# A change to a kernel

A Trainium2 kernel in raw Bass for eight cores. Each change is traced through the code before it is run; then its result is given, and at the end why.

## The inputs

From the reference program:

~~~python
D_MODEL = 1024
BATCH = 8
SEQ = 2048
DEPTH = 1
DEC_BATCH = 128
DEC_SEQ = 8
D_MIX = D_MODEL
D_SSD = D_MIX // 2
SSD_HEAD_DIM = 64
N_SSD_HEADS = D_SSD // SSD_HEAD_DIM
SSD_STATE = 128
SSD_GROUPS = 2
CONV_W = 4
CONV_DIM = D_SSD + 2 * SSD_GROUPS * SSD_STATE
SSD_CHUNK = 64
D_GLA = D_MIX - D_SSD
N_GLA_HEADS = 4
GLA_DV = D_GLA // N_GLA_HEADS
GLA_DK = GLA_DV // 2
GLA_RANK = 16
GLA_GATE_NORMALIZER = 16.0
GLA_CHUNK = 64
D_FF = 2816
EPS = 1e-6
SSD_SPLITS = (D_SSD, CONV_DIM, N_SSD_HEADS)
GLA_SPLITS = (N_GLA_HEADS * GLA_DK, N_GLA_HEADS * GLA_DK, D_GLA, D_GLA, GLA_RANK)
IN_COLS = sum(SSD_SPLITS) + sum(GLA_SPLITS)
def setup_inputs(seed: int = 0) -> dict:
    key = jax.random.key(seed)
    ks = jax.random.split(key, 32)
    nrm = jax.random.normal
    f32 = jnp.float32
    x_prompt = nrm(ks[0], (BATCH, SEQ, D_MODEL), f32)
    x_sample = nrm(ks[1], (DEC_BATCH, DEC_SEQ, D_MODEL), f32)
    state_ssd = 0.3 * nrm(ks[2], (DEPTH, DEC_BATCH, N_SSD_HEADS, SSD_HEAD_DIM, SSD_STATE), f32)
    state_conv = nrm(ks[3], (DEPTH, DEC_BATCH, CONV_W - 1, CONV_DIM), f32)
    state_gla = 0.3 * nrm(ks[4], (DEPTH, DEC_BATCH, N_GLA_HEADS, GLA_DK, GLA_DV), f32)
    g_ffn1 = 1.0 + 0.05 * nrm(ks[5], (DEPTH, D_MODEL), f32)
    w_ffn1_in = nrm(ks[6], (DEPTH, D_MODEL, 2 * D_FF), f32) * D_MODEL ** -0.5
    w_ffn1_out = nrm(ks[7], (DEPTH, D_FF, D_MODEL), f32) * D_FF ** -0.5
    g_mix = 1.0 + 0.05 * nrm(ks[8], (DEPTH, D_MODEL), f32)
    w_in = nrm(ks[9], (DEPTH, D_MODEL, IN_COLS), f32) * D_MODEL ** -0.5
    conv_w = nrm(ks[10], (DEPTH, CONV_W, CONV_DIM), f32) * CONV_W ** -0.5
    conv_b = 0.02 * nrm(ks[11], (DEPTH, CONV_DIM), f32)
    dt0 = jnp.exp(jax.random.uniform(ks[12], (DEPTH, N_SSD_HEADS), f32, np.log(1e-3), np.log(1e-1)))
    dt_bias = dt0 + jnp.log(-jnp.expm1(-dt0))
    a_log = jnp.log(jax.random.uniform(ks[13], (DEPTH, N_SSD_HEADS), f32, 1.0, 16.0))
    d_skip = 1.0 + 0.1 * nrm(ks[14], (DEPTH, N_SSD_HEADS), f32)
    g_ssd_norm = 1.0 + 0.05 * nrm(ks[15], (DEPTH, D_SSD), f32)
    w_gk2 = nrm(ks[16], (DEPTH, GLA_RANK, N_GLA_HEADS * GLA_DK), f32) * GLA_RANK ** -0.5
    b_gk = 0.1 * nrm(ks[17], (DEPTH, N_GLA_HEADS * GLA_DK), f32)
    g_gla_norm = 1.0 + 0.05 * nrm(ks[18], (DEPTH, GLA_DV), f32)
    w_out = nrm(ks[19], (DEPTH, D_MIX, D_MODEL), f32) * D_MIX ** -0.5
    g_ffn2 = 1.0 + 0.05 * nrm(ks[20], (DEPTH, D_MODEL), f32)
    w_ffn2_in = nrm(ks[21], (DEPTH, D_MODEL, 2 * D_FF), f32) * D_MODEL ** -0.5
    w_ffn2_out = nrm(ks[22], (DEPTH, D_FF, D_MODEL), f32) * D_FF ** -0.5
    g_final = 1.0 + 0.05 * nrm(ks[23], (D_MODEL,), f32)
    return {'x_prompt': x_prompt, 'x_sample': x_sample, 'state_ssd': state_ssd,
            'state_conv': state_conv, 'state_gla': state_gla, 'g_ffn1': g_ffn1,
            'w_ffn1_in': w_ffn1_in, 'w_ffn1_out': w_ffn1_out, 'g_mix': g_mix, 'w_in': w_in,
            'conv_w': conv_w, 'conv_b': conv_b, 'dt_bias': dt_bias, 'a_log': a_log,
            'd_skip': d_skip, 'g_ssd_norm': g_ssd_norm, 'w_gk2': w_gk2, 'b_gk': b_gk,
            'g_gla_norm': g_gla_norm, 'w_out': w_out, 'g_ffn2': g_ffn2,
            'w_ffn2_in': w_ffn2_in, 'w_ffn2_out': w_ffn2_out, 'g_final': g_final}
~~~

## The kernel

This version passes the check below. Parts that the changes do not touch are left out, as marked.

~~~python
import numpy as np
import concourse.bass as bass
import concourse.mybir as mybir
from contextlib import ExitStack
from concourse.bass_utils import run_bass_kernel_spmd
F32 = mybir.dt.float32
BF16 = mybir.dt.bfloat16
AF = mybir.ActivationFunctionType
ALU = mybir.AluOpType
NCORES = 8
D = 1024
KC = 8
# ... lines 13 to 17 left out
NT = NCH * 128
# ... lines 19 to 25 left out
PV_G1, PV_GM, PV_G2, PV_GF = 0, 8, 16, 24
# ... lines 27 to 34 left out
NPV = 738
# ... lines 36 to 58 left out
def make_pvec(inp):
    pv = np.zeros((128, NPV), np.float32)
# ... lines 61 to 123 left out
        self.e, self.sem, self.seen = e, sem, {}
    def wait_ge(self, name, value):
        if value > self.seen.get(name, 0):
            self.seen[name] = value
            self.e.wait_ge(self.sem[name], value)
NR = 6
# ... lines 130 to 136 stand in the diff
BASE = [0, 1152]
CHUNKS = [list(range(0, 9)), list(range(9, 17))]
def tile_chunks(h, ti):
    t0, n = TILES[h][ti]
    return list(range(t0 // 128, (t0 + n) // 128))
# ... lines 142 to 149 left out
def norm(j, h, ti):
    return [("NS", j, h, ti), ("N1", j, h, ti)] + [("N2", j, h, ti, kc) for kc in range(8)]
def ahead(units, nrm, gap):
    if not nrm:
        return units
    return nrm[:1] + units[:gap - 1] + weave(units[gap - 1:], nrm[1:])
# ... lines 156 to 162 stand in the diff
    nt = NTILE[h]
    out, m0 = [], 0
    for g, G in enumerate(GROUPS):
# ... lines 166 to 184 left out
def proj_units(h, norms, nxt):
    nt = NTILE[h]
    out = []
    for ti in range(nt):
        v = [("TM", h, "v", c) for c in tile_chunks(h, ti)]
        q = [("QK", h, b, ti) for b in range(2)]
        part = [("GD", h, ti)] + v[:2] + [("GK", h, ti, 0), ("GK", h, ti, 1)] + v[2:]
# ... lines 192 to 198 stand in the diff
    xb = [(cc, ti) for cc in range(8) for ti in range(nt)]
    zg = [("TM", h, w, c) for w in "zg" for c in CHUNKS[h]]
    late = [u for u in zg if nxt and u[3] >= 4]
    other = [("QK", h, b, ti) for b in (2, 3) for ti in range(nt)] + [u for u in zg if u not in late]
    done = 0
    n = len(xb)
    for k in range(n + 3):
        if k == 0:
            out.append(("XH", h) + xb[0])
        if k < n:
            out += [("XB", h) + xb[k], ("XT", h) + xb[k] + (0,)]
        if 2 <= k < n + 2:
            out.append(("XT", h) + xb[k - 2] + (2,))
        if 1 <= k < n + 1:
            out.append(("XT", h) + xb[k - 1] + (1,))
        if k + 1 < n and xb[k + 1][1] == 0:
# ... lines 215 to 224 stand in the diff
        if k >= n:
            out += late[:1]
# ... lines 227 to 235 stand in the diff
    s.append([("SQb", 15), ("LDv", 1)])
    s.append([("y0", 0), ("LDxc", 1)])
    s.append([("tz", 0), ("o4a", 0), ("LDz", 1)])
    s.append([("ssq", 0), ("o4b", 0)])
    s.append([("mty", 0), ("mtg", 0), ("LDg", 1)])
    s.append([("mix", 0), ("zero", 1)])
    return s
# ... lines 243 to 253 stand in the diff
        cs = chunk_slots(p, ps[i + 1] if i + 1 < len(ps) else None)
        for k, steps in enumerate(cs):
            at = start + i * offset + k
            while len(slots) <= at:
                slots.append([])
            slots[at] = slots[at] + steps
# ... lines 260 to 273 left out
def merge(units, slots):
# ... lines 275 to 282 left out
    for s in slots[k:]:
        out += s
    return out
SPACING, SOON = 9000, 16
def make_order():
    nA, nB = NTILE
# ... lines 289 to 295 stand in the diff
    k = pu.index(("XH", 1, 0, 0))
    o += merge(u + pu[:k], rec_slots(0, 8)) + pu[k:]
    o += [("LD" + w, CHUNKS[1][0]) for w in ("a", "qkb", "xc", "z", "v", "g")]
    o += wo_units(0, lambda ti: norm(2, 0, ti))
    u = ffn_units(1, 0, lambda ti: norm(2, 0, nA - 1) if ti == 0 else [], none)
# ... lines 301 to 305 left out
    for ti in range(nA):
# ... lines 307 to 327 left out
class Plan:
    def __init__(self, order):
        self.order, self.at = [], {}
        self.bank_rel = []
        self.slots, self.slot_rel = [], []
        self.xready, self.xn, self.xfree, self.gready, self.gfree = {}, {}, {}, {}, {}
# ... lines 334 to 340 stand in the diff
        slot_of, first_use, last_use = {}, {}, {}
        self.kinds = {}
        xread = [0] * 9
        gread = 0
        rread = ("dv", 0)
        y1pe = 0
        hdv = {}
        def take(i, kind, ring, until):
            b = ring[turn[kind] % len(ring)]
            turn[kind] += 1
            if b in (0, 1, 2) and u[0] not in ("Y2",) and u[1] == 1 and b not in self.states:
                self.states[b] = last[b]
                last[b] = None
                i["states"] = i.get("states", []) + [b]
            i.setdefault(kind, []).append((b, last.get(b)))
            if kind == "ob":
                self.stores[b] += 1
                if u[0] in ("QK", "GA", "XF", "TM", "AT"):
                    self.kinds[(u[1], "a" if u[0] == "AT" else "qkb" if u[0] in ("QK", "GA") else "xc" if u[0] == "XF" else u[2])] = list(self.stores)
                until = ("ob%s" % b, 16 * self.stores[b])
            last[b] = until
# ... lines 362 to 369 left out
        for u in order:
# ... lines 371 to 390 left out
            elif k == "N2":
                j, h, ti, kc = u[1:]
                i["rs"] = self.at[("N1", j, h, ti)]["ac"] + 2
                i["sq"] = self.at[("N1", j, h, ti)]["pe"] + 1
                i["xfree"] = max(xread[b] for b in cols_of(h, ti))
                c["dv"] += 1
                rread = ("dv", c["dv"])
                self.xn.setdefault((j, h, ti), []).append(c["dv"])
# ... lines 399 to 407 stand in the diff
                i["gfree"] = gread
                base = f * FSLOTS
                src = base + m + 4 * g
# ... lines 411 to 445 left out
                ti = u[3] if k in ("XB", "QK") else u[2] if k == "GD" else [t for t in range(NTILE[h]) if u[3] in tile_chunks(h, t)][0]
# ... lines 447 to 520 left out
            elif k == "DE":
                i["du"] = self.dt_ready[CHUNKS[u[1]][0]]
                self.bank_rel.append(("ac", c["ac"] + (5 if u[1] == 0 else 4)))
                c["pe"] += 1
                c["ac"] += 5 if u[1] == 0 else 4
                for ch in CHUNKS[u[1]]:
# ... lines 527 to 538 stand in the diff
                self.slot_rel[s] = c["pe"]
                last_use[s] = u
                first_use.setdefault(s, u)
        self.order = spread(self.order, self.slots, first_use, last_use)
        self.total = c
def build():
    nc = bass.Bass("TRN2", target_bir_lowering=False)
    P = Plan(make_order())
# ... lines 547 to 573 left out
    with es:
        def sb(name, cols, dt=F32):
            return es.enter_context(nc.sbuf_tensor("b_" + name, [128, cols], dt))[:]
        def v3(ap, a):
            return ap.rearrange("p (a b) -> p a b", a=a)
        xT = v3(sb("x", 8 * NT), 8)
# ... lines 580 to 586 left out
        pv = sb("pv", NPV)
# ... lines 588 to 603 left out
        rstd = sb("rstd", 512)
        buf = [sb("buf%d" % i, 512) for i in range(NOB)]
        xg = gTroom[:, 0:4608].bitcast(F32).rearrange("p (j t) -> p j t", j=2)
        gd = gTroom[:, 4608:6912].bitcast(F32)
# ... lines 608 to 610 left out
        xc = v3(sb("xc", 1024, BF16), 8)
        qkb = sb("qkb", 768).rearrange("p (w b t) -> p w b t", w=3, b=2)
        zs = sb("zs", 512)
        gs = sb("gs", 512)
        vt = sb("vt", 512, BF16)
        dtT = v3(sb("dtT", NCH * 8), NCH)
        E3 = v3(sb("E3", NCH * 24), NCH)
# ... lines 618 to 624 stand in the diff
        decv = v3(dec, 8)
        xs = sb("xs", 512, BF16)
        Bt = sb("Bt", 256, BF16)
# ... lines 628 to 648 left out
        S = [carve(512, F32), carve(512, F32), ST] + buf[0:2]
# ... lines 650 to 669 left out
        sem = {n: es.enter_context(nc.semaphore("s_" + n)) for n in names}
# ... lines 671 to 674 left out
        def xtile(h, ti):
            t0, n = TILES[h][ti]
            return t0, n, slice(t0, t0 + n), slice(t0 - BASE[h], t0 - BASE[h] + n)
        def rowpos(h, ti):
            t0 = TILES[h][ti][0]
# ... lines 680 to 689 left out
        with nc.Block() as block:
            @block.tensor
            def _(e):
                at = Waiter(e, sem)
                def mm(out, lhsT, rhs, start=True, stop=True):
                    return e.matmul(out, lhsT=lhsT, rhs=rhs, start=start, stop=stop)
# ... lines 696 to 708 left out
                def N1(i, j, h, ti):
                    t0, n, gsl, xsl = xtile(h, ti)
                    at.wait_ge("onesb", 1)
                    sums(i, (lambda kc: sqm[:, kc, 0:n]) if (j, h) == (0, 1) else (lambda kc: X[:, kc, xsl]), n)
                def Y1(i, h, ti):
                    n = xtile(h, ti)[1]
                    sums(i, lambda kc: sqm[:, kc, 0:n], n)
                def FA(i, f, h, g, m, ti):
                    t0, n, gsl, xsl = xtile(h, ti)
# ... lines 718 to 724 left out
                def FB(i, f, h, g, dc, ti):
                    t0, n, gsl, xsl = xtile(h, ti)
# ... lines 727 to 734 left out
                def fm(i, h, blk, ti, rows, w, step, c0):
                    t0, n, gsl, xsl = xtile(h, ti)
# ... lines 737 to 741 left out
                def GD(i, h, ti):
                    fm(i, h, 0, ti, 40, weights(i["slot"]), 40, 0)
                def XB(i, h, cc, ti):
                    fm(i, h, cc, ti, 128, weights(i["slot"]), 128, (cc % 2) * 1024)
                def QK(i, h, blk, ti):
                    fm(i, h, blk, ti, 128, weights(i["slot"]), 128, (blk % 2) * 1024)
                def GK(i, h, ti, j):
                    t0, n, gsl, xsl = xtile(h, ti)
                    at.wait_ge("wgk", 16)
                    at.wait_ge("ac", i["gd"])
                    mm(bank(i["pe"])[:, 0:n], wgk2[0:16, j * 128:j * 128 + 128], gd[0:16, xsl]).then_inc(sem["pe"], 1)
                def DT(i, h):
                    b = bank(i["pe"])
                    at.wait_ge("ac", i["gd"])
# ... lines 756 to 759 left out
                def DE(i, h):
                    cs = CHUNKS[h]
                    n = len(cs)
                    b = bank(i["pe"])
                    at.wait_ge("dv", i["du"])
                    for k, m in enumerate((TRI, UU, OO)):
# ... lines 766 to 774 stand in the diff
                def AT(i, h, c):
                    b = bank(i["pe"])
                    at.wait_ge("dv", i["du"])
                    for k, ch_ in enumerate(CHUNKS[h][c:c + 4]):
                        x = mm(b[0:8, 128 * k:128 * k + 128], dtA[:, c + k, :], TRI[min(ch_, 1)])
                    x.then_inc(sem["pe"], 1)
                def TM(i, h, w, c):
# ... lines 782 to 789 left out
                def WO(i, h, dc, ti):
                    t0, n, gsl, xsl = xtile(h, ti)
# ... lines 792 to 794 left out
                    at.wait_ge("mix", cs[-1] + 1)
                    c0 = cs[0] - CHUNKS[h][0]
                    for kc in range(8):
# ... lines 798 to 810 stand in the diff
                        x = e.transpose(R3b[:, cc * 128:cc * 128 + 128], xc[:, cc, :], identb)
                    x.then_inc(sem["xsm"], 1)
                def yin(p, b):
# ... lines 814 to 833 left out
                def att(p):
# ... lines 835 to 845 left out
                def om(p):
# ... lines 847 to 854 left out
                    x.then_inc(sem["om"], 1)
# ... lines 856 to 861 left out
                def mix(p):
# ... lines 863 to 870 left out
                def om0(p):
# ... lines 872 to 875 left out
                def SQb(q):
# ... lines 877 to 897 left out
                    for h in range(4):
                        x = mm(Rk[2][64 * (h % 2):64 * (h % 2) + 64, (h // 2) * 128:(h // 2) * 128 + 128],
                               km[i][:, h * 64:h * 64 + 64], vt[:, h * 128:h * 128 + 128])
                    x.then_inc(sem["sgu"], 1)
                def y0(p):
# ... lines 903 to 909 stand in the diff
                    elif u[0] in rec:
                        rec[u[0]](*u[1:])
            @block.scalar
            def _(e):
                at = Waiter(e, sem)
                def act(out, in_, func, **kw):
                    return e.activation(out=out, in_=in_, func=func, **kw)
                def squares(i, h, ti, dst):
                    t0, n, gsl, xsl = xtile(h, ti)
                    for kc in range(8):
                        at.wait_ge("xk%d" % kc if (h, ti) == (0, 0) else xsem[(h, min(ti, NTILE[h] - 1))], 16)
                        at.wait_ge("dv", i["xr"][kc])
                        act(dst(kc), xT[:, kc, gsl], AF.Square).then_inc(sem["ac"], 1)
                def NS(i, j, h, ti):
                    t0, n, gsl, xsl = xtile(h, ti)
# ... lines 925 to 927 left out
                    else:
                        at.wait_ge("pe", i["xfree"])
                        squares(i, h, ti, lambda kc: X[:, kc, xsl])
                def YS(i, h, ti):
                    n = xtile(h, ti)[1]
# ... lines 933 to 938 stand in the diff
                    at.wait_ge(*i["rstd"])
                    at.wait_ge("init", 1)
                    act(rstd[:, 0:n], Dk[i["pe"] % 4][:, 0:n], AF.Ln, bias=epst, scale=1.0 / D).then_inc(sem["ac"], 1)
                    at.wait_ge("ac", i["ac"] + 1)
                    act(rstd[:, 0:n], rstd[:, 0:n], AF.Exp, scale=-0.5).then_inc(sem["ac"], 1)
                def N1(i, j, h, ti):
                    rsqrt(i, h, ti)
                def Y1(i, h, ti):
                    rsqrt(i, h, ti)
                def free(i, kind, k=0):
                    b, until = i[kind][k]
                    if b in i.get("states", []):
                        last_stores(at, b)
                    if until:
                        at.wait_ge(*until)
                    return buf[b]
                def FA(i, f, h, g, m, ti):
# ... lines 956 to 958 left out
                    act(t[:, 0:n], Dk[i["pe"] % 4][:, 0:n], AF.Tanh, scale=0.5).then_inc(sem["ac"], 1)
                def GD(i, h, ti):
                    t0, n, gsl, xsl = xtile(h, ti)
                    at.wait_ge("pe", i["pe"] + 1)
                    e.copy(out=gd[0:40, xsl], in_=Dk[i["pe"] % 4][0:40, 0:n]).then_inc(sem["ac"], 1)
                def GA(i, h, ti):
                    t0, n, gsl, xsl = xtile(h, ti)
                    ls = []
                    for j in range(2):
                        ls.append(free(i, "th", j)[:, 0:n])
                        at.wait_ge("dv", i["xg"][j])
                        act(ls[j], xg[:, j, xsl], AF.Abs).then_inc(sem["ac"], 1)
                    for j in range(2):
                        at.wait_ge("ac", i["ac"] + 1 + j)
                        act(ls[j], ls[j], AF.Exp, scale=-1.0).then_inc(sem["ac"], 1)
                    for j in range(2):
                        at.wait_ge("ac", i["ac"] + 3 + j)
                        act(ls[j], ls[j], AF.Ln, bias=1.0).then_inc(sem["ac"], 1)
                def AX(i):
                    al = pv[:, PV_ALOG:PV_ALOG + 8]
                    at.wait_ge("pvec", 16)
                    act(al, al, AF.Exp).then_inc(sem["ac"], 1)
                def DU(i, h):
# ... lines 982 to 984 left out
                    act(d, dtT[:, cs[0]:cs[-1] + 1, :], AF.Abs).then_inc(sem["ac"], 1)
                    at.wait_ge("ac", i["ac"] + 1)
                    act(d, d, AF.Exp, scale=-1.0).then_inc(sem["ac"], 1)
                    at.wait_ge("ac", i["ac"] + 2)
                    act(d, d, AF.Ln, bias=1.0).then_inc(sem["ac"], 1)
                def DE(i, h):
# ... lines 991 to 994 left out
                    for k in range(3):
                        act(E3[:, cs[0]:cs[-1] + 1, 8 * k:8 * k + 8], v3(b[:, 72 * k:72 * k + 8 * n], n), AF.Exp).then_inc(sem["ac"], 1)
                    act(nac[:, cs[0]:cs[-1] + 1, :], v3(b[:, 0:8 * n], n), AF.Copy, scale=-1.0).then_inc(sem["ac"], 1)
                    if h == 0:
                        act(decS, b[:, 256:384], AF.Exp).then_inc(sem["ac"], 1)
                def AT(i, h, c):
                    n = 128 * len(CHUNKS[h][c:c + 4])
                    o = free(i, "ob")
                    at.wait_ge("pe", i["pe"] + 1)
                    e.copy(out=o[0:8, 0:n], in_=Dk[i["pe"] % 4][0:8, 0:n]).then_inc(sem["ac"], 1)
# ... lines 1005 to 1011 stand in the diff
                    w = pv[:, PV_CW + 24 + cc:PV_CW + 25 + cc]
                    cb = pv[:, PV_CB + cc:PV_CB + cc + 1]
# ... lines 1014 to 1016 left out
                        e.copy(out=rowS[cc % 2][:, :, 3:11], in_=b[:, 0:128].rearrange("p (s t) -> p s t", s=16)).then_inc(sem["ac"], 1)
                    e.copy(out=row[cc % 2][:, o + 3:o + 3 + n - s], in_=b[:, s:n]).then_inc(sem["ac"], 1)
                    if s:
                        act(a[:, 0:128], b[:, 0:128], AF.Identity, scale=w, bias=cb).then_inc(sem["ac"], 1)
                    act(a[:, s:n], b[:, s:n], AF.Identity, scale=w, bias=cb).then_inc(sem["ac"], 1)
                def XF(i, h, cc, ti):
# ... lines 1023 to 1025 left out
                    act(o[:, 0:n], buf[i["pa"][0][0]][:, 0:n], AF.Silu).then_inc(sem["ac"], 1)
                def QK(i, h, blk, ti):
# ... lines 1028 to 1030 left out
                    act(o[:, 0:n], Dk[i["pe"] % 4][:, 0:n], AF.Copy, scale=0.125 if blk < 2 else 1.0).then_inc(sem["ac"], 1)
                def TM(i, h, w, c):
# ... lines 1033 to 1036 left out
                        e.copy(out=o.bitcast(BF16)[:, 0:512], in_=b).then_inc(sem["ac"], 1)
                    else:
                        act(o, b, AF.Silu).then_inc(sem["ac"], 1)
                def gq1(p):
# ... lines 1041 to 1047 left out
                    if p == 0:
                        at.wait_ge("pe", N1F["pe"] + 1)
                        at.wait_ge("outs", 16)
                        act(eq, b, AF.Exp, scale=1.0 / 16.0).then_inc(sem["eq"], 1)
                        act(ek, b, AF.Exp, scale=-1.0 / 16.0).then_inc(sem["ek"], 1)
                        act(decG, b.rearrange("p b (s t) -> p b s t", t=8)[:, :, :, 7], AF.Exp, scale=1.0 / 16.0).then_inc(sem["decG"], 1)
                    else:
                        at.wait_ge("bp", p)
                        act(eq, ek, AF.Exp, scale=1.0 / 16.0).then_inc(sem["eq"], 1)
                        act(ek, ek, AF.Exp, scale=-1.0 / 16.0).then_inc(sem["ek"], 1)
                        act(sm, b.rearrange("p b (s t) -> p b s t", t=64)[:, :, :, 63], AF.Exp, scale=1.0 / 16.0).then_inc(sem["sm"], 1)
                def seg(p):
                    at.wait_ge("yi", p)
                    at.wait_ge("R", p + 1)
                    at.wait_ge("ac", P.dec_ready[p])
                    for h in range(8):
                        x = act(decv[:, h, :], bca[:, h * 128:h * 128 + 128], AF.Exp, bias=nac[:, p, h:h + 1])
                        if h % 4 == 3:
                            x.then_inc(sem["decT"], 1)
                def xst(p):
# ... lines 1068 to 1079 left out
                def att(p):
# ... lines 1081 to 1085 left out
                def o4a(p):
# ... lines 1087 to 1090 left out
                    at.wait_ge("om", p)
# ... lines 1092 to 1103 left out
                def mix(p):
# ... lines 1105 to 1112 left out
                    e.copy(out=mixed[:, c, :, :].rearrange("p k t -> p (k t)"), in_=R2b[:, 0:1024]).then_inc(sem["mix"], 1)
                def SQa(q):
                    i = q % 2
                    at.wait_ge("pe", N1F["pe"] + 1)
                    at.wait_ge("lsS%d" % (q % NSB), 16 * (q // NSB + 1))
                    at.wait_ge("syx", q - 1)
                    e.copy(out=Sb[i], in_=S[q % NSB]).then_inc(sem["sbc"], 1)
# ... lines 1120 to 1126 stand in the diff
                        dense[u[0]](P.at[u], *u[1:])
                    elif u[0] in rec:
                        rec[u[0]](*u[1:])
            @block.vector
            def _(e):
                at = Waiter(e, sem)
                def tt(out, a, b, op):
                    return e.tensor_tensor(out=out, in0=a, in1=b, op=op)
# ... lines 1135 to 1140 left out
                def free(i, kind, k=0):
                    b, until = i[kind][k]
                    if b in i.get("states", []):
                        last_stores(at, b)
                    if until:
                        at.wait_ge(*until)
                    return buf[b]
                def N2(i, j, h, ti, kc):
                    t0, n, gsl, xsl = xtile(h, ti)
                    g = (PV_G1, PV_GM, PV_G2)[j] + kc
                    at.wait_ge("pvg", 16)
                    at.wait_ge("pe", max(i["sq"], i["xfree"]))
                    at.wait_ge("ac", i["rs"])
# ... lines 1154 to 1159 stand in the diff
                def FA(i, f, h, g, m, ti):
                    t0, n, gsl, xsl = xtile(h, ti)
                    s = free(i, "sc")[:, 0:n]
                    at.wait_ge("ac", i["ac"] + 1)
                    stt(s, buf[i["th"][0][0]][:, 0:n], 1.0, Dk[i["pe"] % 4][:, 0:n], ALU.add, ALU.mult).then_inc(sem["dv"], 1)
                    at.wait_ge("dv", i["dv"] + 1)
                    at.wait_ge("pe", max(i["pe"] + 2, i["gfree"]))
                    tt(gT[:, m - sum(GROUPS[:g]), xsl], s, Dk[(i["pe"] + 1) % 4][:, 0:n], ALU.mult).then_inc(sem["dv"], 1)
                def FB(i, f, h, g, dc, ti):
                    t0, n, gsl, xsl = xtile(h, ti)
                    at.wait_ge("dv", i["x"])
                    at.wait_ge("pe", i["pe"] + 1)
                    stt(xT[:, dc, gsl], Dk[i["pe"] % 4][:, 0:n], 0.25, xT[:, dc, gsl], ALU.mult, ALU.add).then_inc(sem["dv"], 1)
                def WO(i, h, dc, ti):
                    t0, n, gsl, xsl = xtile(h, ti)
                    at.wait_ge("dv", i["x"])
                    at.wait_ge("pe", i["pe"] + 1)
                    tt(xT[:, dc, gsl], Dk[i["pe"] % 4][:, 0:n], xT[:, dc, gsl], ALU.add).then_inc(sem["dv"], 1)
                def GK(i, h, ti, j):
                    t0, n, gsl, xsl = xtile(h, ti)
                    at.wait_ge("pe", i["pe"] + 1)
                    ts1(xg[:, j, xsl], Dk[i["pe"] % 4][:, 0:n], pv[:, PV_BGK + j:PV_BGK + j + 1], ALU.add).then_inc(sem["dv"], 1)
                def GA(i, h, ti):
                    t0, n, gsl, xsl = xtile(h, ti)
                    d = i["dv"]
                    nc_ = len(tile_chunks(h, ti))
                    for j in range(2):
                        at.wait_ge("ac", i["ac"] + 5 + j)
                        s = xg[:, j, xsl]
                        stt(s, s, 0.0, buf[i["th"][j][0]][:, 0:n], ALU.min, ALU.subtract).then_inc(sem["dv"], 1)
                    for j in range(2):
                        o = free(i, "ob", j)
                        at.wait_ge("dv", d + 1 + j)
                        for k, ch_ in enumerate(tile_chunks(h, ti)):
                            w = slice(k * 128, k * 128 + 128)
                            m = cst[:, C_SCAN:C_SCAN + 128] if ch_ == 0 else ones_f
                            e.tensor_tensor_scan(o[:, w], m, xg[:, j, xsl][:, w], 0.0, ALU.mult, ALU.add).then_inc(sem["dv"], 1)
                def DT(i, h):
                    cs = CHUNKS[h]
                    at.wait_ge("pe", i["pe"] + 1)
                    tt(dtT[:, cs[0]:cs[-1] + 1, :], v3(Dk[i["pe"] % 4][:, 0:8 * len(cs)], len(cs)),
                       bc(pv[:, PV_DTB:PV_DTB + 8].unsqueeze(1), [128, len(cs), 8]), ALU.add).then_inc(sem["dv"], 1)
                def DU(i, h):
# ... lines 1203 to 1206 left out
                    stt(x, x, 0.0, dts[:, 0:n, :], ALU.max, ALU.add).then_inc(sem["dv"], 1)
                    at.wait_ge("dv", i["dv"] + 1)
                    tt(y, x, bc(pv[:, PV_ALOG:PV_ALOG + 8].unsqueeze(1), [128, n, 8]), ALU.mult).then_inc(sem["dv"], 1)
# ... lines 1210 to 1212 left out
                           bc(SEQ.unsqueeze(2), [128, 16, 8]), ALU.mult).then_inc(sem["dv"], 1)
                def AX(i):
# ... lines 1215 to 1218 left out
                    ts1(al, al, -1.0, ALU.mult).then_inc(sem["dv"], 1)
# ... lines 1220 to 1223 left out
                    e.tensor_copy(out=r[:, o:o + 3], in_=hist[:, cc, :]).then_inc(sem["dv"], 1)
                    if h == 0:
                        at.wait_ge("conv", 16)
                        e.tensor_copy(out=rowS[cc % 2][:, :, 0:3], in_=ch[:, cc, :].rearrange("p (s t) -> p s t", t=3)).then_inc(sem["dv"], 1)
                def XT(i, h, cc, ti, t):
                    n = xtile(h, ti)[1]
                    r, a = row[cc % 2], buf[i["pa"][0][0]]
                    rs = rowS[cc % 2]
# ... lines 1232 to 1238 left out
                        stt(aS, rs[:, :, t:t + 8], w, aS, ALU.mult, ALU.add).then_inc(sem["dv"], 1)
                    stt(a[:, s:n], r[:, o + t:o + t + n - s], w, a[:, s:n], ALU.mult, ALU.add).then_inc(sem["dv"], 1)
                    if t == 0 and two:
                        e.tensor_copy(out=ch[:, cc, :].rearrange("p (s t) -> p s t", t=3), in_=rs[:, :, 8:11]).then_inc(sem["dv"], 1)
                    if t == 0 and ti == NTILE[h] - 1:
                        e.tensor_copy(out=hist[:, cc, :], in_=r[:, o + n - s:o + n - s + 3]).then_inc(sem["dv"], 1)
                def gq2(p):
# ... lines 1246 to 1254 left out
                def scm(p):
# ... lines 1256 to 1260 left out
                def xd(p):
# ... lines 1262 to 1284 left out
                def y0(p):
                    at.wait_ge("syx", 16)
                    ysum(0, Rk[3][:, 0:512])
                def att(p):
# ... lines 1289 to 1291 left out
                def om(p):
# ... lines 1293 to 1311 left out
                def mtg(p):
# ... lines 1313 to 1315 left out
                    for h in range(4):
                        c = slice(h * 128, h * 128 + 128)
                        stt(mtok[:, 512 + h * 128:640 + h * 128], b[:, c], rs4[:, h:h + 1], gs[:, c], ALU.mult, ALU.mult).then_inc(sem["mtg"], 1)
                def SQa(q):
# ... lines 1320 to 1323 left out
                    ts1(Bm[i], Bt, SEQ[:, q:q + 1], ALU.mult).then_inc(sem["bm"], 1)
                    at.wait_ge("ktc", 1)
                    at.wait_ge("sgu", q - 1)
                    ts1(km[i], ktT, SEQ[:, q:q + 1], ALU.mult).then_inc(sem["km"], 1)
                def SQb(q):
# ... lines 1329 to 1331 left out
                    tt(s, s, Rk[3][:, 0:512], ALU.add).then_inc(sem["sadd"], 1)
# ... lines 1333 to 1335 left out
                    tt(g, g, Rk[2][:, 0:256].rearrange("p (b v) -> p b v", b=2), ALU.add).then_inc(sem["gadd"], 1)
                    at.wait_ge("gadd", q + 1)
                    at.wait_ge("decG", 1)
                    tt(g, g, bc(decG[:, :, q:q + 1], [128, 2, 128]), ALU.mult).then_inc(sem["gmul"], 1)
# ... lines 1340 to 1342 left out
                dense = dict(N2=N2, Y2=Y2, FA=FA, FB=FB, WO=WO, GK=GK, GA=GA, AX=AX, DT=DT, DU=DU, XH=XH, XT=XT)
                rec = dict(gq2=gq2, scm=scm, xd=xd, y=y, y0=y0, att=att, om=om, ssq=ssq, o4b=o4b, mty=mty, mtg=mtg, SQa=SQa, SQb=SQb)
# ... lines 1345 to 1350 left out
            def _(e):
                at = Waiter(e, sem)
                def tt(out, a, b, op):
                    return e.tensor_tensor(out=out, in0=a, in1=b, op=op)
                def WL(s):
                    src, cols = P.slots[s]
                    if s >= NR:
                        at.wait_ge("pe", P.slot_rel[s - NR])
                    elif s == 0:
                        at.wait_ge("xk5", 16)
# ... lines 1361 to 1366 stand in the diff
                        at.wait_ge("ac", i["ac"] + 1)
                        tt(o.rearrange("p (h v) -> p h v", h=4), o.rearrange("p (h v) -> p h v", h=4),
                           bc(ggla.unsqueeze(1), [128, 4, 128]), ALU.mult).then_inc(sem["pl"], 1)
                def R(p):
# ... lines 1371 to 1373 left out
                    tt(b, b, bc(NEG[min(p, 1)].unsqueeze(1), [128, 8, 128]), ALU.add).then_inc(sem["R"], 1)
                def gq1(p):
                    if p > 0:
# ... lines 1377 to 1379 left out
                        tt(ek, b, bc(b[:, :, 63:64], [128, 2, 128]), ALU.subtract).then_inc(sem["bp"], 1)
                def gq2(p):
                    at.wait_ge("attm", p)
                    at.wait_ge("ek", p + 1)
                    tt(kt, qkb[:, 1, :, :], ek, ALU.mult).then_inc(sem["kt"], 1)
# ... lines 1385 to 1387 left out
                def xd(p):
                    at.wait_ge("tz", 2 * p - 1)
                    at.wait_ge("xsb", 2 * p + 1)
                    tt(hs(t2), hs(xs), bc(dsk.unsqueeze(2), [128, 8, 64]), ALU.mult).then_inc(sem["t2"], 1)
                    if p > 0:
                        at.wait_ge("ac", P.dec_ready[p])
# ... lines 1394 to 1396 left out
                        tt(hs(ST), hs(ST), bc(E3[:, p, 16:24].unsqueeze(2), [128, 8, 64]), ALU.mult).then_inc(sem["dST"], 1)
                def att(p):
                    if p > 0:
                        at.wait_ge("sm", p)
                        at.wait_ge("SGn", 2 * (p - 1))
                        at.wait_ge("om", p - 1)
                        at.wait_ge("zero", 3)
                        tt(SGb, SG, bc(sm[:, :, 0:1], [128, 2, 128]), ALU.mult).then_inc(sem["SGb"], 1)
                        tt(SG, SG, bc(sm[:, :, 1:2], [128, 2, 128]), ALU.mult).then_inc(sem["dSG"], 1)
                def tz(p):
                    at.wait_ge("t1", 2 * p + 2)
                    at.wait_ge("t2", p + 1)
                    tt(t1, t1, t2, ALU.add).then_inc(sem["tz"], 1)
                    at.wait_ge("tz", 2 * p + 1)
                    at.wait_ge("ldz", 16 * (p + 1))
                    tt(t1, t1, zs, ALU.mult).then_inc(sem["tz"], 1)
                def ssq(p):
                    at.wait_ge("ms2", p + 1)
                    at.wait_ge("mty", 2 * p)
                    tt(rs2[:, 0:2], ss2[:, 2:4], bc(nhalf, [128, 2]), ALU.pow).then_inc(sem["rs2"], 1)
                def o4b(p):
                    at.wait_ge("ms4", p + 1)
                    at.wait_ge("mtg", 4 * p)
                    tt(rs4, ms4, bc(nhalf, [128, 4]), ALU.pow).then_inc(sem["rs4"], 1)
                def SQa(q):
# ... lines 1422 to 1430 left out
                    e.tensor_copy(out=Cm[i][:, :, o], in_=xc[:, 6:8, o]).then_inc(sem["cm"], 1)
# ... lines 1432 to 1436 left out
                    at.wait_ge("ac", P.dec_ready[0])
                    tt(hs(s), hs(s), bc(decS.rearrange("p (q h) -> p q h", q=16)[:, q, :].unsqueeze(2), [128, 8, 64]), ALU.mult).then_inc(sem["sdec"], 1)
                def zero(p):
                    for b in "SG":
                        at.wait_ge("os%s2" % b, 16 * len(range(2, 16, NSB)))
                    e.memset(ST, 0.0).then_inc(sem["zero"], 1)
# ... lines 1443 to 1449 stand in the diff
                        dense[u[0]](P.at[u], *u[1:])
                    elif u[0] in rec:
                        rec[u[0]](*u[1:])
            @block.sync
            def _(e):
                at = Waiter(e, sem)
                def out(i, dst, src, k=0):
# ... lines 1457 to 1463 stand in the diff
                    k = len(tile_chunks(h, ti))
                    for j in range(2):
                        at.wait_ge("dv", i["dv"] + 2 + (j + 1) * k)
                        out(i, qkb_t[:, 2, j, t0:t0 + n], buf[i["ob"][j][0]][:, 0:n], j)
                def QK(i, h, blk, ti):
                    t0, n, gsl, xsl = xtile(h, ti)
                    at.wait_ge("ac", i["ac"] + 1)
                    out(i, qkb_t[:, blk // 2, blk % 2, t0:t0 + n], buf[i["ob"][0][0]][:, 0:n])
                def XF(i, h, cc, ti):
                    t0, n, gsl, xsl = xtile(h, ti)
                    at.wait_ge("ac", i["ac"] + 1)
                    out(i, xc_t[:, cc, t0:t0 + n], buf[i["ob"][0][0]].bitcast(BF16)[:, 0:n])
                def TM(i, h, w, c):
# ... lines 1477 to 1483 left out
                    else:
                        at.wait_ge("pl", i["pl"] + 1)
                        out(i, zg_t[c, :, 1, :], o)
                def stored(p, w):
                    for b, n in enumerate(P.kinds[(0 if p < CHUNKS[1][0] else 1, w)]):
                        at.wait_ge("ob%d" % b, 16 * n)
                def AT(i, h, c):
# ... lines 1491 to 1494 left out
                def LDa(p):
# ... lines 1496 to 1498 left out
                def LDxc(p):
# ... lines 1500 to 1507 left out
                    e.dma_start(out=xc, in_=xc_t[:, :, p * 128:p * 128 + 128]).then_inc(sem["ldxc"], 16)
                def LDqkb(p):
# ... lines 1510 to 1515 left out
                def LDv(p):
# ... lines 1517 to 1521 left out
                def LDz(p):
# ... lines 1523 to 1525 left out
                def LDg(p):
# ... lines 1527 to 1529 left out
                def LS(q):
                    k = q % NSB
                    at.wait_ge("pe", N1F["pe"] + 1)
                    if q in (3, 4):
                        for b in (q - 3, 2):
                            at.wait_ge(*P.states[b])
# ... lines 1536 to 1539 left out
                def SQb(q):
# ... lines 1541 to 1552 left out
                def om(p):
# ... lines 1554 to 1564 left out
                for kc in range(8):
                    e.dma_start(out=xT[:, kc, 0:384], in_=xv[:, kc, 0:384]).then_inc(sem["xk%d" % kc], 16)
                    if kc == 3:
# ... lines 1568 to 1578 stand in the diff
                dense = dict(Y2=Y2, GA=GA, AT=AT, QK=QK, XF=XF, TM=TM, XT=XT)
                rec = dict(LDa=LDa, LDxc=LDxc, LDqkb=LDqkb, LDv=LDv, LDz=LDz, LDg=LDg, LS=LS, SQa=SQa, SQb=SQb, y=y, om=om)
                for u in P.order:
                    if u[0] in dense:
                        dense[u[0]](P.at[u], *u[1:])
                    elif u[0] in rec:
                        rec[u[0]](*u[1:])
                for b in range(NOB):
                    at.wait_ge("ob%d" % b, 16 * P.stores[b])
# ... lines 1588 to 1592 left out
def prep_core_inputs(inp, core):
    xp = np.asarray(inp["x_prompt"][core], np.float32)
    xs = np.asarray(inp["x_sample"][16 * core:16 * core + 16], np.float32).reshape(128, D)
# ... lines 1596 to 1642 left out
    return tuple(np.ascontiguousarray(p, dtype=np.float32) for p in parts)
# ... lines 1644 to 1646 left out
~~~

## The check

Each version is built for the chip and then run in the instruction-level simulator with its race detector on. The run must end, and the outputs must be finite and agree with the reference within bounds. A version can fail by a data race, a semaphore race, a deadlock, NaN or inf, wrong values, a read of memory that it has not written, or a refusal by the build. The simulator fills memory that was never written with NaN and refuses most reads of bytes that still belong to an earlier tile.

## Change 1, to the kernel above

~~~diff
--- before.py
+++ after.py
@@ -130,7 +130,7 @@
 NPA = 4
 NSB = 5
 NOB = 8
-OB_GATES, OB_XBC, OB_END = (0, 1, 2, 3, 6, 7), (0, 1, 2, 3, 4, 5), (0, 1, 2, 3)
+OB_GATES, OB_XBC, OB_END, OB_LAST = (0, 1, 2, 3, 6, 7), (0, 1, 2, 3, 4, 5), (0, 1, 2, 3), tuple(range(8))
 TH, SC, PA = (4, 5), (6, 7), (6, 7, 8, 9)
 TILES = [[(0, 384), (384, 384), (768, 384)], [(1152, 512), (1664, 512), (1664, 256), (1920, 256)]]
 NTILE = [3, 2]
@@ -156,7 +156,7 @@
 def tile_by_tile(of_tile, last, tiles):
     out = of_tile(tiles[0])
     for before, ti in zip(tiles, tiles[1:]):
-        out += ahead(of_tile(ti), last(before), 4)
+        out += ahead(of_tile(ti), last(before), 2)
     return out
 HEAD = [3, 4]
 def ffn_units(f, h, norms, last, end=None):
@@ -192,7 +192,7 @@
         if ti > 0:
             part.insert(2, ("GA", h, ti - 1))
         if ti == nt - 1:
-            part += [("DT", h), q[0], ("GA", h, ti), ("DU", h)] + nxt[:1] + [q[1], ("DE", h)] + [("AT", h, c) for c in range(0, len(CHUNKS[h]), 4)] + nxt[1:2]
+            part += [("DT", h), q[0], ("GA", h, ti), ("DU", h)] + nxt[:1] + [q[1]] + nxt[1:2]
         else:
             part += q
         out += ahead(part, norms(ti), 3)
@@ -215,10 +215,12 @@
             out.append(("XH", h) + xb[k + 1])
         if k >= 3:
             out.append(("XF", h) + xb[k - 3])
+        if k == 1:
+            out.append(("DE", h))
+        if k in (2, 3, 4) and 4 * (k - 2) < len(CHUNKS[h]):
+            out.append(("AT", h, 4 * (k - 2)))
         if k == n // 2:
             out += nxt[10:11]
-        if k == n and nxt:
-            out += [("LDa", 0), ("LDqkb", 0), ("LDv", 0)]
         upto = len(other) * min(k + 1, n) // n
         out += other[done:upto]
         done = upto
@@ -227,9 +229,10 @@
             late = late[1:]
     if not nxt:
         return out
-    return out + [("LDxc", 0)] + nxt[2:10] + late[:2] + nxt[11:] + [("LS", q) for q in range(3)] + late[2:] + [("LDz", 0), ("LDg", 0)]
+    loads = [("LD" + w, 0) for w in ("a", "qkb", "xc", "v", "z", "g")] + [("LS", q) for q in range(3)]
+    return out + nxt[2:10] + late[:2] + nxt[11:] + late[2:] + loads
 def sample_slots():
-    s = [[("R", 0), ("gq1", 0)], [("seg", 0), ("gq2", 0)], [("xs", 0), ("scm", 0), ("LDqkb", 1), ("LDa", 1)], [("xd", 0)],
+    s = [[("R", 0), ("gq1", 0)], [("seg", 0), ("gq2", 0)], [("xs", 0), ("gt", 0), ("scm", 0), ("LDqkb", 1), ("LDa", 1)], [("xd", 0)],
          [("att", 0), ("om0", 0)], [("SQa", 0)]]
     for q in range(1, 16):
         s.append([("SQa", q), ("SQb", q - 1)])
@@ -243,11 +246,11 @@
 def chunk_slots(p, nxt):
     def ld(w):
         return [("LD" + w, nxt)] if nxt is not None else []
-    return [[("R", p), ("gq1", p)], [("seg", p), ("gq2", p)], [("xs", p), ("scm", p)] + ld("qkb") + ld("a"), [("xd", p)],
+    return [[("R", p), ("gq1", p)], [("seg", p), ("gq2", p)], [("xs", p), ("gt", p), ("scm", p)] + ld("qkb") + ld("a"), [("xd", p)],
             [("y", p)], [("att", p), ("tz", p)] + ld("xc"), [("om", p), ("ssq", p), ("o4a", p)] + ld("z"),
             [("mty", p), ("o4b", p)] + ld("v"), [("mtg", p)] + ld("g"), [("mix", p)]]
 def rec_slots(h, offset):
-    slots = [[]] + (sample_slots() if h == 0 else [])
+    slots = [[], [], [], []] + sample_slots() if h == 0 else [[]]
     ps = [p for p in CHUNKS[h] if p > 0]
     start = len(slots)
     for i, p in enumerate(ps):
@@ -289,7 +292,7 @@
     none = lambda ti: []
     o = norm(0, 0, 0)
     o += ffn_units(0, 0, lambda ti: norm(0, 0, ti + 1) if ti + 1 < nA else [], lambda ti: norm(1, 0, ti))
-    o.insert(o.index(("N1", 0, 0, nA - 1)) + 1, ("AX",))
+    o.insert(o.index(("N1", 1, 0, 0)) + 1, ("AX",))
     o += proj_units(0, lambda ti: norm(1, 0, nA - 1) if ti == 0 else [], norm(0, 1, 0) + norm(0, 1, 1)[:2])
     u = ffn_units(0, 1, lambda ti: norm(0, 1, 1)[2:] if ti == 0 else [], lambda ti: norm(1, 1, ti))
     pu = proj_units(1, lambda ti: norm(1, 1, 1) if ti == 0 else [], [])
@@ -334,7 +337,7 @@
         self.dt_ready, self.dec_ready = {}, {}
         c = dict(pe=0, ac=0, dv=0, pl=0)
         turn = dict(ob=0, th=0, sc=0, pa=0)
-        self.row_rel, self.room, self.roompe = {}, {}, {}
+        self.row_rel, self.room = {}, {}
         self.states = {}
         last = {}
         self.stores = [0] * NOB
@@ -399,9 +402,15 @@
             elif k == "Y2":
                 h, ti, kc = u[1:]
                 i["rs"] = self.at[("Y1", h, ti)]["ac"] + 2
-                c["dv"] += 1
-                take(i, "ob", OB_END, None)
-                rread = ("dv", c["dv"])
+                i["x"] = self.xready[(h, ti, kc)]
+                take(i, "ob", OB_END if ti < 2 else OB_LAST, None)
+                i["pool"] = (h, ti) == (1, 0) or (ti == 3 and kc in (1, 4, 7))
+                if i["pool"]:
+                    c["pl"] += 1
+                    c["ac"] += 1
+                else:
+                    c["dv"] += 1
+                rread = ("pl", c["pl"]) if i["pool"] else ("dv", c["dv"])
             elif k == "FA":
                 f, h, g, m, ti = u[1:]
                 i["xn"] = self.xn[(0 if f == 0 else 2, h, ti)]
@@ -527,12 +536,10 @@
                     self.dec_ready[ch] = c["ac"]
             elif k == "AT":
                 i["du"] = self.dt_ready[CHUNKS[u[1]][0]]
-                take(i, "ob", OB_GATES, None)
+                take(i, "ob", OB_XBC, None)
                 self.bank_rel.append(("ac", c["ac"] + 1))
                 c["pe"] += 1
                 c["ac"] += 1
-                self.room[u[1]] = max(self.room[u[1]], i["du"])
-                self.roompe[u[1]] = c["pe"]
             for s in use:
                 while len(self.slot_rel) <= s:
                     self.slot_rel.append(0)
@@ -618,7 +625,8 @@
         nac = v3(sb("nac", NCH * 8), NCH)
         bca = sb("bca", 1024)
         dts = v3(gd[:, 0:72], 9)
-        dtA = v3(gd[:, 72:144], 9)
+        dtAf = sb("dtA", 72)
+        dtA = v3(dtAf, 9)
         t12 = sb("t12", 1024)
         t1, t2 = t12[:, 0:512], t12[:, 512:1024]
         dec = sb("dec", 1024, BF16)
@@ -766,9 +774,9 @@
                         o = b[:, 72 * k:72 * k + 8 * n]
                         if h == 0:
                             mm(o[:, 0:8], m[0], dtA[:, 0, :])
-                            x = mm(o[:, 8:], m[1], gd[:, 80:72 + 8 * n])
+                            x = mm(o[:, 8:], m[1], dtAf[:, 8:8 * n])
                         else:
-                            x = mm(o, m[1], gd[:, 72:72 + 8 * n])
+                            x = mm(o, m[1], dtAf[:, 0:8 * n])
                     if h == 0:
                         x = mm(b[:, 256:384], ones_f, rhq)
                     x.then_inc(sem["pe"], 1)
@@ -798,13 +806,14 @@
                         c = (dc % 2) * 1024 + kc * 128
                         x = mm(b[:, 0:n].rearrange("p (c t) -> p c t", t=128), w[:, c:c + 128], mixed[:, c0:c0 + len(cs), kc, :], kc == 0, kc == 7)
                     x.then_inc(sem["pe"], 1)
-                def seg(p):
+                def gt(p):
                     at.wait_ge("mix", p)
                     at.wait_ge("ldxc", 16 * (p + 1))
                     for g in range(2):
                         x = mm(Rk[2][:, 128 + 128 * g:256 + 128 * g], xc[:, 4 + g, :], xc[:, 6 + g, :])
                     x.then_inc(sem["gtm"], 1)
                 def xst(p):
+                    at.wait_ge("ldxc", 16 * (p + 1))
                     at.wait_ge("t1", 2 * p)
                     at.wait_ge("SGn", 2 * (p - 1))
                     for cc in range(6):
@@ -903,7 +912,7 @@
                     at.wait_ge("sadd", 16)
                     yin(0, Rk[3])
                 dense = dict(N1=N1, Y1=Y1, FA=FA, FB=FB, GD=GD, XB=XB, QK=QK, GK=GK, DT=DT, DE=DE, AT=AT, TM=TM, WO=WO)
-                rec = dict(seg=seg, xs=xst, y=y, att=att, om=om, mix=mix, om0=om0, SQb=SQb, y0=y0)
+                rec = dict(gt=gt, xs=xst, y=y, att=att, om=om, mix=mix, om0=om0, SQb=SQb, y0=y0)
                 for u in P.order:
                     if u[0] in dense:
                         dense[u[0]](P.at[u], *u[1:])
@@ -933,6 +942,12 @@
                     at.wait_ge("pe", WOE[1])
                     at.wait_ge("pe", i["y1"])
                     squares(i, h, ti, lambda kc: sqm[:, kc, 0:n])
+                def Y2(i, h, ti, kc):
+                    n = xtile(h, ti)[1]
+                    if i["pool"]:
+                        o = buf[i["ob"][0][0]][:, 0:n]
+                        at.wait_ge("pl", i["pl"] + 1)
+                        act(o, o, AF.Copy, scale=pv[:, PV_GF + kc:PV_GF + kc + 1]).then_inc(sem["ac"], 1)
                 def rsqrt(i, h, ti):
                     n = xtile(h, ti)[1]
                     at.wait_ge("pe", i["pe"] + 1)
@@ -1005,7 +1020,6 @@
                 def XB(i, h, cc, ti):
                     t0, n, gsl, xsl = xtile(h, ti)
                     b = Dk[i["pe"] % 4]
-                    at.wait_ge("pe", P.roompe[h])
                     at.wait_ge(*i["row"])
                     a = free(i, "pa")
                     at.wait_ge("pe", i["pe"] + 1)
@@ -1120,7 +1134,7 @@
                     at.wait_ge("lsG%d" % (q % NSB), 16 * (q // NSB + 1))
                     at.wait_ge("som", q - 1)
                     e.copy(out=Gb[i], in_=G[q % NSB]).then_inc(sem["gbc"], 1)
-                dense = dict(NS=NS, YS=YS, N1=N1, Y1=Y1, FA=FA, GD=GD, GA=GA, AX=AX, DU=DU, DE=DE, AT=AT, XB=XB, XF=XF, QK=QK, TM=TM)
+                dense = dict(NS=NS, YS=YS, N1=N1, Y1=Y1, Y2=Y2, FA=FA, GD=GD, GA=GA, AX=AX, DU=DU, DE=DE, AT=AT, XB=XB, XF=XF, QK=QK, TM=TM)
                 rec = dict(gq1=gq1, seg=seg, xs=xst, y=y, att=att, o4a=o4a, ssq=ssq, mix=mix, SQa=SQa)
                 for u in P.order:
                     if u[0] in dense:
@@ -1154,6 +1168,8 @@
                     stt(X[:, kc, xsl], xT[:, kc, gsl], pv[:, g:g + 1], rstd[:, 0:n], ALU.mult, ALU.mult).then_inc(sem["dv"], 1)
                 def Y2(i, h, ti, kc):
                     t0, n, gsl, xsl = xtile(h, ti)
+                    if i["pool"]:
+                        return
                     o = free(i, "ob")
                     at.wait_ge("ac", i["rs"])
                     stt(o[:, 0:n], xT[:, kc, gsl], pv[:, PV_GF + kc:PV_GF + kc + 1], rstd[:, 0:n], ALU.mult, ALU.mult).then_inc(sem["dv"], 1)
@@ -1361,6 +1377,15 @@
                     elif s == 4:
                         at.wait_ge("x1", 16)
                     e.dma_start(out=slotv(s)[:, 0:cols], in_=wst_d[src, :, 0:cols]).then_inc(sem["w%d" % (s % NR)], 16)
+                def Y2(i, h, ti, kc):
+                    t0, n, gsl, xsl = xtile(h, ti)
+                    if i["pool"]:
+                        b, until = i["ob"][0]
+                        if until:
+                            at.wait_ge(*until)
+                        at.wait_ge("ac", i["rs"])
+                        at.wait_ge("dv", i["x"])
+                        tt(buf[b][:, 0:n], xT[:, kc, gsl], rstd[:, 0:n], ALU.mult).then_inc(sem["pl"], 1)
                 def TM(i, h, w, c):
                     if w == "g":
                         o = buf[i["ob"][0][0]]
@@ -1443,7 +1468,7 @@
                     e.memset(STb, 0.0).then_inc(sem["zero"], 1)
                     e.memset(SG, 0.0).then_inc(sem["zero"], 1)
                 e.memset(qz, 0.0).then_inc(sem["qz0"], 1)
-                dense = dict(TM=TM)
+                dense = dict(TM=TM, Y2=Y2)
                 rec = dict(WL=WL, R=R, gq1=gq1, gq2=gq2, xd=xd, att=att, tz=tz, ssq=ssq, o4b=o4b, SQa=SQa, zero=zero)
                 for u in P.order:
                     if u[0] in dense:
@@ -1457,7 +1482,10 @@
                     e.dma_start(out=dst, in_=src).then_inc(sem["ob%d" % i["ob"][k][0]], 16)
                 def Y2(i, h, ti, kc):
                     t0, n, gsl, xsl = xtile(h, ti)
-                    at.wait_ge("dv", i["dv"] + 1)
+                    if i["pool"]:
+                        at.wait_ge("ac", i["ac"] + 1)
+                    else:
+                        at.wait_ge("dv", i["dv"] + 1)
                     out(i, yT_d[kc * 128:kc * 128 + 128, t0:t0 + n], buf[i["ob"][0][0]][:, 0:n])
                 def GA(i, h, ti):
                     t0, n, gsl, xsl = xtile(h, ti)
@@ -1568,11 +1596,11 @@
                         e.dma_start(out=pv[:, 0:PV_CW], in_=pvec_d[:, 0:PV_CW]).then_inc(sem["pvg"], 16)
                 for (h, ti), n in xsem.items():
                     if (h, ti) == (1, 0):
+                        at.wait_ge("w5", 16)
                         e.dma_start(out=pv[:, PV_CW:], in_=pvec_d[:, PV_CW:]).then_inc(sem["pvec"], 16)
                         e.dma_start(out=cst, in_=consts_d).then_inc(sem["consts"], 16)
                         e.dma_start(out=wgk2[0:16, :], in_=wgk2_d).then_inc(sem["wgk"], 16)
                         e.dma_start(out=ch, in_=sconv_d.rearrange("p (k s) -> p k s", k=8)).then_inc(sem["conv"], 16)
-                        at.wait_ge("w5", 16)
                     if (h, ti) != (0, 0):
                         c = xtile(h, ti)[2]
                         e.dma_start(out=xT[:, :, c], in_=xv[:, :, c]).then_inc(sem[n], 16)
~~~

### Trace

1. Hunks in order.
   - Constants: `OB_LAST = tuple(range(8))`, and the `tile_by_tile` gap goes 4 to 2.
   - `proj_units`: `DE` and `AT` leave the gate part. `DE` is issued at k=1 of the XB loop and `AT` at k=2,3,4. All chunk-0 loads move to the end.
   - Slots: a new `gt` step, and three more empty slots before the sample.
   - `AX` is inserted after `N1(1,0,0)`.
   - Plan: `roompe` and the `room` update in AT go. `Y2` gains `x`, `pool` and ring `OB_LAST`. `AT` takes `OB_XBC`.
   - `dtA` gets its own 72-column tile.
   - PE `seg` becomes `gt`, and `xst` gains an `ldxc` wait.
   - Y2 gets Pool, ACT and SP parts. The `w5` wait moves ahead of the pvec, consts, wgk and conv loads.

2. `dtA` slices. Old `gd[:, 80:72 + 8 * n]` was dtA columns 8 to 8n, and the new `dtAf[:, 8:8 * n]` is the same. For h=1, `gd[:, 72:72+8n]` maps to `dtAf[:, 0:8 * n]`. With n=9 the h=0 widths are 8 and 64, and with n=8 the h=1 width is 64. They agree. The growth is 288 bytes per partition.

3. Is every AT still emitted? For h=0, `4*(k-2) < 9` at k=2,3,4 gives c=0,4,8. For h=1, `< 8` gives 0,4. Those are the old ranges.

4. dtA now lives across halves. Can `DU(1)` on DVE write it while PE still reads it for DE(0) or AT(0)? Between them DVE runs `FA` and `FB` of h=1, each with `at.wait_ge("pe", i["pe"] + 1)` for matmuls issued after AT(0). Matmuls complete in program order by the Trainium skill's TensorE page, so the reads are over.

5. `P.roompe` left XB, and AT no longer raises `room` to `du`. `dts` still sits in `gd[:, 0:72]`, and DVE reads it in `stt(x, x, 0.0, dts...)`. May an XB copy on ACT overwrite it first? DE on PE waits `dv >= du`. DE on ACT reads that PE result, and its first `act` follows a wait in left-out lines. So ACT units after DE (k=1) come after the DU reads.
   Only the XBs of k=0 and k=1 precede DE. For h=0 these are (0,0) and (0,1); for h=1, (0,0) and (0,1). All use `row[0]`.

6. Where `row[0]` and `rowS` lie, and what `i["row"]` contains, is in left-out lines. Evidence on hand: XH on DVE writes the row heads and `rowS`, and the diff removes no roompe wait from it. PE's AT reads of the old dtA carried no other printed protection against XH. That fits `row` heads and `rowS` lying clear of that part of gd. It does not prove that `row[0]` misses `dts`, so a residual risk remains.

7. `rhq` is now read by DE after two XBs. Its place is left out too. If it shared bytes with `row[0]` the values would be clobbered. Nothing printed says that it does.

8. AT's ring. `OB_XBC` is 0 to 5, while PA is 6 to 9. AT now falls where `pa` buffers are live, so leaving 6 and 7 out is needed. Buffers 4 and 5 are shared with TH, but `take` records `last[b]` for every ring, and ACT's `free` waits on it. The `kinds` snapshot for "a" is still made in `take`, and LDa comes after AT in the order.

9. Loads at the end. `stored(p, w)` uses snapshots from units that all precede the loads. SP runs in order, and each wait refers to an earlier unit. LS waits for `N1F`, printed. LDa at the old k==n place would also have followed AT; the new place is later still.

10. `gt`. PE order in the slot is `xs`, then `gt`, with `scm` in the same slot afterwards. `gt` waits `mix >= p` and `ldxc`. `xst` lost the `mix` wait it inherited from `seg`. Can it overwrite R3 early? There the old `seg` at 8+1=9 already stood just behind it. `xst` keeps `t1 >= 2p` and `SGn >= 2(p-1)`, and its read of `xc` has the new `ldxc` line. ACT's `mix` copy reads R2b, not R3b. The exact waits inside `mix` on PE are left out. `gt` writes Rk[2] only after `mix >= p`, as before. ACT's `seg` keeps its entry in ACT's dictionary, and `gt` is in PE's.

11. AX. `GK` reads `pv[:, PV_BGK...]` with no pvec wait printed. ACT `AX` waits pvec. The AX arithmetic on DVE needs ACT's result, though its wait is left out. `N1(1,0,0)` comes from `last(0)` inside `ffn_units(0,0)`, before `proj_units(0)`, so AX still precedes GK and XB.

12. The SP start-up waits `w5 >= 16` before pvec. That wait stood a few lines lower already, before the same x load. Pool WL(5) depends on early loads; the printed `x1` and `xk5` waits concern loads issued before (1,0). No cycle appears.

13. Y2 with `pool`, first trip (1,0,0). Pool waits the buffer's `until`, `ac >= rs` and `dv >= x`, then multiplies xT by rstd and increments pl. ACT waits `pl >= i["pl"]+1`, scales in place, and increments ac. SP waits `ac >= i["ac"]+1` and stores. The Plan adds one pl and one ac and no dv, and DVE returns early. All counts match. For ti=3, kc 1,4,7 go to Pool and the other five stay on DVE.

14. Does `rread` lose a reader? It holds one pair. (1,0) is all Pool, so the next Y1 waits pl at the eighth and Pool's increments are its own. Earlier DVE readers were awaited by Y1(1,0). Tile (1,2) is all DVE. Tile 3 mixes, and kc=7 leaves only pl; a following rsqrt would miss dv. By the tile list, tile 3 holds the last columns (1920 to 2176), so no later Y1 is expected, though the tail order is left out.

15. `OB_LAST` also applies to (0,2), where buffers 4 to 7 may serve FA as th and sc. FA's `free` waits `ob` through `last`, and Y2 waits FA's entry. `self.xready[(h, ti, kc)]` needs keys for ti 2 and 3. FB carries ti, but the line setting them is left out.

16. Operands. Pool's fp32 `tensor_tensor` with `ALU.mult` in SBUF, as here, is legal. ACT Copy with a per-partition scale is within what the ScalarE page allows: scale may be a `[128,1]` pointer. `PV_GF` at 24..31 is in the first pv load, which DVE's N2 awaited, and ACT follows through xT.

17. Weighing. No certain failure is printed. The riskiest access is XB's early writes against `dts` (and `rhq`); from k=2 on, DE's `at.wait_ge("dv", i["du"])` orders them, and the first two touch `row[0]` only. The forecast is a pass, with a data race as the main alternative.

Verdict before the run: it passes the check (chance of passing: 70 in 100).

### Result

The version passed the check. It also gave the right result on a Trainium2 chip.

## Why change 1 passed

A near version failed with a data race:

~~~text
RaceCondition: Single-core race (core 0)
READ(b_xc) without proper synchronization with prior op WRITE(b_xc) that updates s_ldxc to 16, but this READ only waited on s_ldxc >= 0. The prior op is SDMA packets on HWDGE queue of SP (qSPDynamicHW) engines 0,1,2,3,4,5,6,7,8,9,10,11,12,13,14,15 (#92 on engine 0).
Prior Instruction I-16690 :  SP DMACopy out=[dt.bfloat16@b_xc_set:[[1024, 128], [128, 8], [1, 128]]] in=[dt.bfloat16@xc_t_set:[[2176, 1024], [1, 1], [1, 128]]] queue=qSPDynamicHW mode=Copy oob_is_err=True cce_op=AluOpType.bypass single_packet=False ant_dge_precooked=False  update:S[s_ldxc]+=16
[cut]
~~~

From that version to this one:

~~~diff
--- before.py
+++ after.py
@@ -814,4 +814,5 @@
                     x.then_inc(sem["gtm"], 1)
                 def xst(p):
+                    at.wait_ge("ldxc", 16 * (p + 1))
                     at.wait_ge("t1", 2 * p)
                     at.wait_ge("SGn", 2 * (p - 1))
~~~

The change replaces PE's `seg` by `gt` and moves it. The old PE `seg(p)` stood a slot before `xs` and held `at.wait_ge("ldxc", 16 * (p + 1))`, so the in-order PE queue and `Waiter` covered the transposes of `xc` in `xst`. The new slot is `[("xs", p), ("gt", p), ("scm", p)]`: `xst` now reads `xc[:, cc, :]` before `gt` waits for anything.

The near version lacks only the `ldxc` line in `xst`. Its message says a read of `b_xc` "only waited on s_ldxc >= 0" while the SP load brings `s_ldxc` to 16. That is the first load, `LDxc(0)`. The reader is not named in the part shown, but the one added line stands in `xst`, ahead of its transposes of `xc`, and `gt` after it has its own `ldxc` wait; as the version with that line passes, the reader is the transposes of `xst(0)`. With the line, `xst(0)` waits for 16 and `xst(p)` for 16(p+1), the full count of each load.

The message shows the breach, and the Trainium skill's DMA page gives the rule: all the data has landed only at the full increment of 16, and here PE had not waited for it.

The `mix` wait also now follows `xs` on PE. Printed lines show `gt`, which writes `Rk[2]`, keeping that wait, while `xst` writes `R3b` and keeps its own `t1` and `SGn` waits.

The trace in hindsight. The forecast was right. Step 10 decided it: "its read of `xc` has the new `ldxc` line" closes the very hole of the near version, though in one clause and without saying that the wait had been inherited from `seg`. Step 17 named XB against `dts` as riskiest instead. Two details in it are false, though neither changes the forecast. Step 4 gives DVE's `FA` the wait `at.wait_ge("pe", i["pe"] + 1)`, which only `FB` has; `FA` waits for `max(i["pe"] + 2, i["gfree"])`, which is no weaker. Step 17 says that the first two XBs touch `row[0]` only, but the printed XB also writes its `pa` buffer. Steps 6, 7, 14 and 15 rested on left-out lines: where `row[0]` and `rhq` lie, the tail order, and the `xready` keys. The pass settles these for this version: no race was reported there, and the chip's result was right.

To carry over. When a step that holds a semaphore wait is moved behind another step on the same engine, list every later reader that relied on that wait through queue order, and check that each still has a wait for the load's full count, its own or an earlier one on that engine, or follows it through a wait on another engine's work that had itself waited for that count.
